# A change to a kernel

A Trainium2 kernel in raw Bass. Each change is traced through the code before it is run; then its result is given, and at the end why.

## The inputs

From the reference program:

~~~python
D_MODEL = 2048
BATCH = 1
SEQ = 256
DEPTH = 1
HEAD_DIM = 64
N_FOX_HEADS = 16
N_DIL_HEADS = 16
FOX_WIDTH = N_FOX_HEADS * HEAD_DIM
DIL_WIDTH = N_DIL_HEADS * HEAD_DIM
MIX_WIDTH = FOX_WIDTH + DIL_WIDTH
ROPE_THETA = 500000.0
ROPE_DIM = HEAD_DIM // 4
DILATED_PAIRS = ((128, 1), (512, 4), (2048, 16))
Q_BLOCK = 128
PEER_HEADS = 8
PEER_N_KEYS = 128
PEER_N_EXPERTS = PEER_N_KEYS * PEER_N_KEYS
PEER_KEY_DIM = 256
PEER_HALF = PEER_KEY_DIM // 2
PEER_TOPK = 16
PEER_TOKEN_BLOCK = 128
RMS_EPS = 1e-6
IN_COLS = 3 * FOX_WIDTH + N_FOX_HEADS + 3 * DIL_WIDTH
MIX_WIDTH_2 = D_MODEL
SWA_WIDTH = 3 * MIX_WIDTH_2 // 8
SWA_HEADS = SWA_WIDTH // HEAD_DIM
SWA_KV_HEADS = SWA_HEADS // 3
SWA_GROUP = SWA_HEADS // SWA_KV_HEADS
WINDOW = 128
SWA_BLOCK = 128
REL_BUCKETS = 32
REL_MAX_DIST = 128
GLA_WIDTH = 3 * MIX_WIDTH_2 // 8
GLA_HEADS = 4
GLA_DV = GLA_WIDTH // GLA_HEADS
GLA_DK = GLA_DV // 2
GLA_LOWRANK = 16
GLA_CHUNK = 64
GATE_NORMALIZER = 16.0
GATE_LOG_MIN = -1.0
def setup_inputs(seed=0):
    out = dict(first_inputs(seed))
    for name, value in second_inputs(seed + 1).items():
        if name != "x":
            out[name + "_2"] = value
    return out
def setup_inputs(seed=0):
    import zlib
    import numpy as np
    out = dict(_drawn_inputs(seed))
    spreads = {}
    factors = {'fox_out_gain': 4.153,
     'dil_out_gain': 3.711,
     'ffn_norm_gain': 22.267,
     'swa_sinks_2': 8.0,
     'gla_gate_b_2': 3.729,
     'gla_norm_2': 10.525,
     'sb_out_norm_2': 8.475,
     'swa_out_norm_2': 4.149,
     'norm_mlp_2': 2.997}
    for name, (base, spread) in spreads.items():
        noise = np.random.default_rng([zlib.crc32(name.encode()), seed]).standard_normal(out[name].shape)
        drawn = base * np.exp(spread * noise) if base else spread * noise
        out[name] = __import__('jax').numpy.asarray(drawn.astype(out[name].dtype))
    for name, factor in factors.items():
        out[name] = (out[name] * factor).astype(out[name].dtype)
    return out
~~~

## The kernel

This version passes the check below. Parts that the changes do not touch are left out, as marked.

~~~python
from contextlib import ExitStack
import numpy as np
import concourse.bass as bass
from concourse import mybir
ALU = mybir.AluOpType
ACT = mybir.ActivationFunctionType
F32 = mybir.dt.float32
F32R = mybir.dt.float32r
BF16 = mybir.dt.bfloat16
U32 = mybir.dt.uint32
AX = mybir.AxisListType.X
P = 128
S = 256
NT = S // P
D = 2048
KT = D // P
HD = 64
EPS = 1e-6
NEG = -1e30
SUB = 8
RING = 4
WIDE = 512
IN1 = 6160
FQ, FK, FV, FG, DQ, DK, DV = 0, 1024, 2048, 3072, 3088, 4112, 5136
FOX_H = DIL_H = 16
IN2 = 5136
AQ, AK, AV, BQ, BK, BV, BR, BL, CQ, CK, CV = 0, 768, 1024, 1280, 1664, 2048, 2816, 3584, 3600, 4112, 4624
SWA_H, SWA_G = 12, 3
GLA_H, GLA_K, GLA_V, GLA_R = 4, 96, 192, 16
SB_H = 8
PH, TOPK, NKEY = 8, 16, 128
# ... lines 32 to 38 stand in the diff
K_COLS = 1570
TW = 383
# ... lines 41 to 64 left out
        count = (dist >= 0) * ((dist <= 128) * 1.0 + (dist % 4 == 0) + (dist % 16 == 0))
# ... lines 66 to 83 left out
def build(nc, a, out):
    ctx = ExitStack()
    with ctx:
        def sb(name, shape, dt=F32, stack=ctx):
            return stack.enter_context(nc.sbuf_tensor(name, shape, dt))
        def sem(name):
            return ctx.enter_context(nc.semaphore(name))
        raw = sb("raw", [P, RING, 2 * WIDE])
        w_hi = sb("w_hi", [P, RING, 2 * WIDE], F32R)
        w_lo = sb("w_lo", [P, RING, 2 * WIDE], F32R)
# ... lines 94 to 99 stand in the diff
        proj2 = big[:, 0:NT * IN2].rearrange("p (t n) -> p t n", t=NT)
        mix = big[:, 12320:16416].rearrange("p (t n) -> p t n", t=NT)
        gain = big[:, 16416:18464]
        last_gain = big[:, 0:D]
        pq = big[:, 0:4096].rearrange("p (t n) -> p t n", t=NT)
        pqT = big[:, 4096:8192].rearrange("p (g s) -> p g s", g=16)
        skT = big[:, 8192:10240].rearrange("p (g n) -> p g n", g=16)
        sc = big[:, 10240:14336].rearrange("p (t g n) -> p t g n", t=NT, g=16)
        cand = big[:, 14336:16384]
        top_v = big[:, 0:512].rearrange("p (t g k) -> p t g k", t=NT, g=16)
        top_i = big[:, 512:1024].rearrange("p (t g k) -> p t g k", t=NT, g=16)
        top_f = big[:, 1024:1536].rearrange("p (t g k) -> p t g k", t=NT, g=16)
        best_v = big[:, 1536:1792].rearrange("p (t g k) -> p t g k", t=NT, g=PH)
        best_c = big[:, 1792:2048].rearrange("p (t g k) -> p t g k", t=NT, g=PH)
        rank = big[:, 2048:2560].rearrange("p (s t n) -> p s t n", s=2, t=NT)
        ranku = big[:, 2560:2816]
        chosen = big[:, 2816:3584].rearrange("p (s t n) -> p s t n", s=3, t=NT)
        gsum = big[:, 3584:3616].rearrange("p (s n) -> p s n", s=2)
        scr = big[:, 3616:3872]
        chosenT = big[:, 16416:17184].rearrange("p (s n) -> p s n", s=3)
        gates = big[:, 0:S * HALF_J].rearrange("p (s j) -> p j s", j=HALF_J)
        gates_w = big[:, 0:S * HALF_J]
        hid = big[:, 17184:18208].rearrange("p (t n) -> p t n", t=NT)
        with ExitStack() as part:
            x_hi = sb("x_hi", [P, KT, S], F32R, part)
            x_lo = sb("x_lo", [P, KT, S], F32R, part)
            a_hi = sb("a_hi", [P, KT, S], F32R, part)
# ... lines 127 to 135 stand in the diff
            probT = sb("probT", [P, 2, 3 * P], F32, part)
            hs = sb("hs", [P, 4, 5, 2], F32, part)
            fg = sb("fg", [P, 4, 2, 16], F32, part)
            cumT = sb("cumT", [16, 2, S], F32, part)
# ... lines 140 to 168 left out
            sbb = sb("sbb", [P, 4, 3 * P], F32, part)
            sb1 = sb("sb1", [P, 4, 3 * P], F32, part)
# ... lines 171 to 176 stand in the diff
            return kc[:, at:at + n]
        raw_loaded = [sem(f"raw_loaded{i}") for i in range(RING)]
        hi_made, lo_made, chunk_used = sem("hi_made"), sem("lo_made"), sem("chunk_used")
# ... lines 180 to 185 stand in the diff
        squared, var_made, rooted, normed = sem("squared"), sem("var_made"), sem("rooted"), sem("normed")
        x_turned, x_hi_made, x_lo_made = sem("x_turned"), sem("x_hi_made"), sem("x_lo_made")
        qk_turned, qk_copied, scored = sem("qk_turned"), sem("qk_copied"), sem("scored")
        max_made, exp_made, counted = sem("max_made"), sem("exp_made"), sem("counted")
        p_turned, p_copied, pv_made, head_out = sem("p_turned"), sem("p_copied"), sem("pv_made"), sem("head_out")
        gate_abs, gate_soft, gate_log = sem("gate_abs"), sem("gate_soft"), sem("gate_log")
        cum_made, cum_copied, roped = sem("cum_made"), sem("cum_copied"), sem("roped")
        act_step, dve_step, pool_step = sem("act_step"), sem("dve_step"), sem("pool_step")
        masks_made, rel_ready, rel_made, row_copied = sem("masks_made"), sem("rel_ready"), sem("rel_made"), sem("row_copied")
        pq_turned, pq_copied, sc_made, sc_copied = sem("pq_turned"), sem("pq_copied"), sem("sc_made"), sem("sc_copied")
        gate_diff, gate_exp, chosen_made = sem("gate_diff"), sem("gate_exp"), sem("chosen_made")
        ch_turned, ch_copied = sem("ch_turned"), sem("ch_copied")
        one1_made, is2_made, one2_made, g_summed, g_copied = sem("one1_made"), sem("is2_made"), sem("one2_made"), sem("g_summed"), sem("g_copied")
        bl_turned, bl_copied, gpre_made = sem("bl_turned"), sem("bl_copied"), sem("gpre_made")
        gla_abs, gla_soft, gla_log = sem("gla_abs"), sem("gla_soft"), sem("gla_log")
        gla_sum, gla_exp, gla_ops = sem("gla_sum"), sem("gla_exp"), sem("gla_ops")
        gla_dec, gla_decexp = sem("gla_dec"), sem("gla_decexp")
        gt_made, gt_copied, gs_made, gs_masked = sem("gt_made"), sem("gt_copied"), sem("gs_made"), sem("gs_masked")
        gd_made, state_made, go_made, go_copied = sem("gd_made"), sem("state_made"), sem("go_made"), sem("go_copied")
        sb_abs, sb_soft, sb_log, sb_sum = sem("sb_abs"), sem("sb_soft"), sem("sb_log"), sem("sb_sum")
        sb_add, sb_exp, sb_w = sem("sb_add"), sem("sb_exp"), sem("sb_w")
        br_exp, mixed2 = sem("br_exp"), sem("mixed2")
        out_stored = sem("out_stored")
# ... lines 209 to 215 stand in the diff
            acts += {"act": nb, "add": 0, "both": nb // 2}[kind]
            adds += {"act": 0, "add": nb, "both": nb // 2}[kind]
        all_blocks, all_acts, all_adds = blocks, acts, adds
        def after(name):
            b, x, y, nb = sections[name]
            kind = {"in1": (1, 0), "query": (1, 0), "in2": (1, 0), "out1": (0, 1), "out2": (0, 1)}.get(name, (.5, .5))
            return b + nb, x + int(nb * kind[0]), y + int(nb * kind[1])
        def bank(parity, t):
            return 2 * parity + t
        def over_blocks(eng, nb, block):
# ... lines 226 to 229 left out
                block(3, 1)
            else:
# ... lines 232 to 237 stand in the diff
        mix1_segs = [(0, 1024), (1024, 1024)]
        mix2_segs = [(0, 768)] + [(768 + GLA_V * i, GLA_V) for i in range(GLA_H)] + [(1536, 512)]
# ... lines 240 to 243 left out
        def _(sp):
            def load(B, c, src):
                q = SUB * B + c
                if not static(q) or q >= RING:
                    sp.wait_ge(lo_made, q - RING + 1)
                n = src.shape[1] * src.shape[2]
                sp.dma_start(raw[:, c % RING, 0:n], src.rearrange("p k n -> p (k n)")).then_inc(raw_loaded[c % RING], 16)
# ... lines 251 to 256 left out
            def rounds(name, first_round, count, w_in, w_out):
                b0 = sections[name][0]
                def one(r):
                    for i in range(8):
                        for c in range(SUB):
                            w = w_in if i < 4 else w_out
                            load(b0 + 8 * r + i, c, w[4 * (first_round + r) + i % 4, c])
                one(0)
                with sp.Fori(1, count) as r:
                    one(r)
# ... lines 267 to 274 stand in the diff
            sp.wait_ge(normed, NT * len(norms))
            sp.dma_start(out[0].rearrange("(t p) d -> p t d", p=P), h[:]).then_inc(out_stored, 16)
            sp.wait_ge(out_stored, 16)
        @block.gpsimd
        def _(pool):
            steps = [0]
            def step(ins):
                steps[0] += 1
                ins.then_inc(pool_step, 1)
                pool.wait_ge(pool_step, steps[0])
# ... lines 285 to 296 left out
            pool.wait_ge(chunk_used, SUB * after("query")[0])
            pool.dma_start(skT, a["peer_sub_keys"]).then_inc(small_loaded, 16)
            for half in range(2):
                base = 32 * half
                def batch(n, slot, half=half, base=base):
                    pool.wait_ge(is2_made, base + n + 1)
                    at = bass.ds(8 * n, 8)
# ... lines 304 to 315 stand in the diff
            step(nc.gpsimd.memset(gw[:], 0.0))
            step(nc.gpsimd.memset(blT[:], 0.0))
# ... lines 318 to 342 left out
        def split_hi(act, B, c, n):
            q = SUB * B + c
            act.wait_ge(raw_loaded[c % RING], 16 * (2 * B + c // RING + 1))
            if not static(q) or q >= RING:
                act.wait_ge(chunk_used, q - RING + 1)
            act.activation(w_hi[:, c % RING, 0:2 * n], raw[:, c % RING, 0:2 * n], ACT.Copy).then_inc(hi_made, 1)
        def split_lo(dve, B, c, n):
            q = SUB * B + c
            dve.wait_ge(hi_made, q + 1)
            nc.vector.tensor_tensor(w_lo[:, c % RING, 0:2 * n], raw[:, c % RING, 0:2 * n],
                                    w_hi[:, c % RING, 0:2 * n].bitcast(F32), ALU.subtract).then_inc(lo_made, 1)
        @block.scalar
        def _(act):
            steps = [0]
            def step(ins):
                steps[0] += 1
                ins.then_inc(act_step, 1)
                act.wait_ge(act_step, steps[0])
            def norm(k):
                src, _, segs = norms[k]
                if k in (0,):
                    act.wait_ge(x_loaded, 16)
# ... lines 365 to 371 stand in the diff
                    act.wait_ge(head_out, FOX_H + DIL_H + SWA_H + SB_H)
                    act.wait_ge(go_copied, GLA_H * NT)
# ... lines 374 to 403 left out
            def rounds(name, h0, count, func):
                b0 = sections[name][0]
                def one(r):
                    for i in range(8):
                        B = b0 + 8 * r + i
                        for c in range(SUB):
                            if c == 3 and 1 <= i <= 4:
                                act.wait_ge(chunk_used, SUB * B)
                                before = h0 + 4 * r + i - 1
                                if not static(before) or before > 0:
                                    act.wait_ge(hid_turned, before)
                                for t in range(NT):
                                    last = act.activation(hid[:, t], ps[:, bank((i - 1) % 2, t), :], func)
                                last.then_inc(copied_out, 1)
                            split_hi(act, B, c, WIDE)
                            if c == 4 and 2 <= i <= 4:
                                split_hidden(r, i - 2)
                            if c == 7 and i == 4:
# ... lines 422 to 430 stand in the diff
                one(0)
                with act.Fori(1, count) as r:
                    one(r)
# ... lines 434 to 474 left out
            for g in range(8):
                act.wait_ge(pq_turned, g + 1)
                act.activation(pqT[:, 2 * g:2 * g + 2, :].rearrange("p k s -> p (k s)"), ps[:, 4 + g % 2, :],
                               ACT.Copy).then_inc(pq_copied, 1)
            for n in range(8):
                t, g = n // 4, n % 4
# ... lines 481 to 503 stand in the diff
            act.wait_ge(row_copied, 1)
# ... lines 505 to 537 left out
            for n in range(SB_H + 4):
# ... lines 539 to 545 left out
                if 3 <= n <= SB_H + 2:
                    i = n - 3
                    act.wait_ge(sb_add, i + 1)
                    act.activation(sbw[:, i % 4], sbb[:, i % 4], ACT.Exp).then_inc(sb_exp, 1)
            norm(5)
            for t in range(NT):
                act.activation(proj2[:, t, BQ:BQ + 768], proj2[:, t, BR:BR + 768], ACT.Exp, scale=-1.0).then_inc(br_exp, 1)
            turn_hi(4)
# ... lines 554 to 560 stand in the diff
            V = nc.vector
            steps = [0]
            def step(ins):
                steps[0] += 1
                ins.then_inc(dve_step, 1)
                dve.wait_ge(dve_step, steps[0])
# ... lines 567 to 595 left out
            def add_block(B, parity, at):
                dve.wait_ge(chunk_used, SUB * (B + 1))
                for t in range(NT):
                    last = V.tensor_tensor(h[:, t, at * WIDE:(at + 1) * WIDE], ps[:, bank(parity, t), :],
                                           h[:, t, at * WIDE:(at + 1) * WIDE], ALU.add)
                last.then_inc(added_out, 1)
            def gemm(name, n, adds):
                b0, _, _, nb = sections[name]
                def blk(b, parity):
                    for c in range(SUB):
                        if c == 3 and adds and b > 0:
                            add_block(b0 + b - 1, 1 - parity, b - 1)
                        split_lo(dve, b0 + b, c, n)
# ... lines 609 to 622 stand in the diff
                    V.tensor_tensor(a_lo[:, 4 * i:4 * i + 4, :].rearrange("p k s -> p (k s)"), pair,
                                    a_hi[:, 4 * i:4 * i + 4, :].rearrange("p k s -> p (k s)").bitcast(F32),
                                    ALU.subtract).then_inc(hid_lo, 1)
                def one(r, first):
                    for i in range(8):
                        B = b0 + 8 * r + i
# ... lines 629 to 639 stand in the diff
                                rest(r, 3)
                one(0, True)
                with dve.Fori(1, count) as r:
                    one(r, False)
                add_block(b0 + 8 * count - 1, 1, 3)
# ... lines 645 to 727 left out
            gemm("query", WIDE, False)
            def best(v, i, vals, work):
                step(V.max(v[:, 0:8], vals))
                V.max_index(i[:, 0:8].bitcast(U32), v[:, 0:8], vals)
# ... lines 732 to 797 stand in the diff
            gemm("in2", N2, False)
            dve.wait_ge(copied_out, after("in2")[1])
# ... lines 800 to 890 left out
            for t in range(NT):
# ... lines 892 to 894 left out
                step(V.reciprocal(e, e))
                step(V.tensor_tensor(e, e, r, ALU.mult))
                V.tensor_tensor(mix[:, t, 768:1536], mix[:, t, 768:1536], e, ALU.mult).then_inc(mixed2, 1)
            turn_lo(4)
# ... lines 899 to 905 stand in the diff
            mm = pe.matmul
            def turn(k, due):
                due()
                for g in range(8):
                    if g >= 2 or k > 0:
                        pe.wait_ge(x_lo_made, 8 * k + g - 1)
                    for kk in range(2):
                        for t in range(NT):
                            at = 2 * g + kk
# ... lines 915 to 917 left out
            def chunk(B, parity, c, n, hi, lo):
                pe.wait_ge(lo_made, SUB * B + c + 1)
                for kk in range(2):
                    k = 2 * c + kk
                    wh = w_hi[:, c % RING, kk * n:kk * n + n]
                    wl = w_lo[:, c % RING, kk * n:kk * n + n]
                    for t in range(NT):
                        o = ps[:, bank(parity, t), 0:n]
                        xh, xl = hi[:, k, t * P:t * P + P], lo[:, k, t * P:t * P + P]
                        mm(o, xh, wh, start=(k == 0), stop=False)
                        mm(o, xh, wl, start=False, stop=False)
                        last = mm(o, xl, wh, start=False, stop=(k == KT - 1))
                last.then_inc(chunk_used, 1)
# ... lines 931 to 1045 left out
            for g in range(8):
                if g >= 2:
                    pe.wait_ge(pq_copied, g - 1)
                for kk in range(2):
                    for t in range(NT):
                        at = 2 * g + kk
# ... lines 1052 to 1055 left out
            for n in range(8):
                t, g = n // 4, n % 4
                if n >= 2:
                    pe.wait_ge(sc_copied, n - 1)
                for j in range(4):
# ... lines 1061 to 1089 stand in the diff
            turn(3, lambda: pe.wait_ge(normed, NT * 5))
            gemm("in2", 3, N2, "act")
            pe.wait_ge(copied_out, after("in2")[1])
# ... lines 1093 to 1151 left out
            for n in range(SB_H + 6):
# ... lines 1153 to 1164 left out
                if 3 <= n <= SB_H + 2:
# ... lines 1166 to 1173 left out
                    mm(o[:, S:3 * P], KC(K_SUF), l1[:, S:3 * P], start=True, stop=True).then_inc(sb_sum, 1)
                if 5 <= n <= SB_H + 4:
                    i = n - 5
                    at = CV + HD * i
                    pv(i1 + i, sb_w, i + 1, sbw[:, i % 4], proj2[:, 0, at:at + HD], proj2[:, 1, at:at + HD])
            turn(4, lambda: pe.wait_ge(mixed2, NT))
# ... lines 1180 to 1186 stand in the diff
def kernel(**inputs):
    import concourse.bacc as _bacc
# ... lines 1189 to 1215 left out
~~~

## The check

Each version is built for the chip and then run in the instruction-level simulator with its race detector on. The run must end, and the outputs must be finite and agree with the reference within bounds. A version can fail by a data race, a semaphore race, a deadlock, NaN or inf, wrong values, a read of memory that it has not written, or a refusal by the build. The simulator fills memory that was never written with NaN and refuses most reads of bytes that still belong to an earlier tile.

## Change 1, to the kernel above

~~~diff
--- before.py
+++ after.py
@@ -32,7 +32,7 @@
 HALF_J = 64
 N1, NB1 = 440, 14
 N2, NB2 = 428, 12
-ROUNDS_HALF, MLP_ROUNDS = 4, 4
+PEER_ROUNDS, MLP_ROUNDS = 8, 4
 C_IDENT, C_IOTA = 0, 128
 K_UTRI, K_ONES, K_SUF, K_GTRI, K_GBLK, K_COS, K_SIN, K_HALF, K_MASK, K_COUNT, K_STRICT = (
     0, 128, 256, 384, 512, 640, 656, 672, 674, 1058, 1442)
@@ -94,6 +94,7 @@
         h = sb("h", [P, NT, D])
         fix = sb("fix", [P, 256])
         ident_b = sb("ident_b", [P, P], BF16)
+        back = sb("back", [P, NT, WIDE])
         stats = sb("stats", [P, 4, 16])
         big = sb("big", [P, 18464])
         proj1 = big[:, 0:NT * IN1].rearrange("p (t n) -> p t n", t=NT)
@@ -127,9 +128,9 @@
             a_lo = sb("a_lo", [P, KT, S], F32R, part)
         with ExitStack() as part:
             sb("beside", [P, 2 * KT * S], F32, part)
-            one1 = sb("one1", [P, 2, 8, P], F32, part)
-            is2 = sb("is2", [P, 2, 8, HALF_J], F32, part)
-            one2 = sb("one2", [P, 2, 8, HALF_J], F32, part)
+            one1 = sb("one1", [P, 4, 8, P], F32, part)
+            is2 = sb("is2", [P, 4, 8, HALF_J], F32, part)
+            one2 = sb("one2", [P, 4, 8, HALF_J], F32, part)
         with ExitStack() as part:
             qkT = sb("qkT", [HD, 2, 2 * S], F32, part)
             prob = sb("prob", [P, 2, 3 * P], F32, part)
@@ -171,6 +172,7 @@
         ps = ctx.enter_context(nc.psum_tensor("ps", [P, 8, 512], F32))
         ps_flat = ps[:].rearrange("p b n -> p (b n)")
         rel_rows = nc.dram_tensor("rel_rows", (SWA_H, P, TW + 1), F32, kind="Internal").ap()
+        hid_rows = nc.dram_tensor("hid_rows", (4 * PEER_ROUNDS, P, NT * WIDE), F32, kind="Internal").ap()
         ident = fix[:, C_IDENT:C_IDENT + P]
         iota = fix[:, C_IOTA:C_IOTA + P]
         def KC(at, n=P):
@@ -180,6 +182,7 @@
         copied_out, added_out = sem("copied_out"), sem("added_out")
         hid_turned, hid_full = sem("hid_turned"), sem("hid_full")
         hid_hi, hid_lo = sem("hid_hi"), sem("hid_lo")
+        spilled, reloaded = sem("spilled"), sem("reloaded")
         fix_loaded, kc_loaded, x_loaded = sem("fix_loaded"), sem("kc_loaded"), sem("x_loaded")
         gain_loaded, small_loaded, stats_set = sem("gain_loaded"), sem("small_loaded"), sem("stats_set")
         rows_stored, bias_loaded = sem("rows_stored"), sem("bias_loaded")
@@ -209,7 +212,7 @@
         sections = {}
         blocks = acts = adds = 0
         for name, nb, kind in (("in1", NB1, "act"), ("out1", 4, "add"), ("query", 4, "act"),
-                               ("peer0", 8 * ROUNDS_HALF, "both"), ("peer1", 8 * ROUNDS_HALF, "both"),
+                               ("peer", 8 * PEER_ROUNDS, "both"),
                                ("in2", NB2, "act"), ("out2", 4, "add"), ("mlp", 8 * MLP_ROUNDS, "both")):
             sections[name] = (blocks, acts, adds, nb)
             blocks += nb
@@ -232,6 +235,9 @@
                 with eng.Fori(0, nb // 2 - 1) as i:
                     block(2 * i + 2, 0)
                     block(2 * i + 3, 1)
+        GATES_AT = {0: 74, 1: 4}
+        def batches_at(half, pos):
+            return [m for m in range(32) if GATES_AT[half] + 3 * m // 2 == pos]
         def static(v):
             return isinstance(v, int)
         whole = [(0, D)]
@@ -267,8 +273,23 @@
             gemm("in1", a["w_in"])
             gemm("out1", a["w_out"])
             gemm("query", a["peer_query"])
-            rounds("peer0", 0, ROUNDS_HALF, a["peer_down"], a["peer_up"])
-            rounds("peer1", ROUNDS_HALF, ROUNDS_HALF, a["peer_down"], a["peer_up"])
+            b0 = sections["peer"][0]
+            def phase(up, nd, nu):
+                for i in range(4):
+                    for c in range(SUB):
+                        w = a["peer_up"][4 * nu + i, c] if up else a["peer_down"][4 * nd + i, c]
+                        load(b0 + 4 * (nd + nu) + i, c, w)
+            with sp.Fori(0, 4) as r:
+                phase(False, r, 0)
+            with sp.Fori(0, 2) as r:
+                phase(True, r + 4, r)
+                phase(False, r + 4, r + 1)
+            with sp.Fori(0, 2) as r:
+                phase(True, 6, r + 2)
+            with sp.Fori(0, 2) as r:
+                phase(False, r + 6, 4)
+            with sp.Fori(0, 4) as r:
+                phase(True, 8, r + 4)
             gemm("in2", a["w_in_2"])
             gemm("out2", a["w_out_2"])
             rounds("mlp", 0, MLP_ROUNDS, a["w_mlp_in_2"], a["w_mlp_out_2"])
@@ -304,12 +325,10 @@
                     nc.gpsimd.tensor_tensor(
                         one2[:, slot], is2[:, slot],
                         chosenT[:, 2, at].unsqueeze(2).to_broadcast([P, 8, HALF_J]), ALU.mult).then_inc(one2_made, 1)
-                batch(0, 0)
-                batch(1, 1)
-                with pool.Fori(0, 15) as i:
-                    batch(2 * i + 2, 0)
-                    batch(2 * i + 3, 1)
-            pool.wait_ge(added_out, after("peer1")[2])
+                with pool.Fori(0, 8) as i:
+                    for slot in range(4):
+                        batch(4 * i + slot, slot)
+            pool.wait_ge(added_out, after("peer")[2])
             spread(gain, a["final_norm_gain"]).then_inc(gain_loaded, 16)
             pool.wait_ge(normed, NT * 4)
             spread(gain, a["norm_mix_2"][0]).then_inc(gain_loaded, 16)
@@ -365,7 +384,7 @@
                 if k in (1,):
                     act.wait_ge(head_out, FOX_H + DIL_H)
                 if k in (2, 3, 6, 7):
-                    act.wait_ge(added_out, after({2: "out1", 3: "peer1", 6: "out2", 7: "mlp"}[k])[2])
+                    act.wait_ge(added_out, after({2: "out1", 3: "peer", 6: "out2", 7: "mlp"}[k])[2])
                 if k == 4:
                     act.wait_ge(normed, NT * 4)
                 if k == 5:
@@ -422,9 +441,8 @@
                                 split_hidden(r, 3)
                 def split_hidden(r, i):
                     pair = ps[:, 4 + 2 * (i % 2):6 + 2 * (i % 2), :].rearrange("p b n -> p (b n)")
-                    if func == ACT.Relu:
-                        act.wait_ge(hid_turned, h0 + 4 * r + i + 1)
-                        act.activation(pair, pair, ACT.Square).then_inc(hid_full, 1)
+                    act.wait_ge(hid_turned, h0 + 4 * r + i + 1)
+                    act.activation(pair, pair, ACT.Square).then_inc(hid_full, 1)
                     act.wait_ge(hid_full, h0 + 4 * r + i + 1)
                     act.activation(a_hi[:, 4 * i:4 * i + 4, :].rearrange("p k s -> p (k s)"), pair,
                                    ACT.Copy).then_inc(hid_hi, 1)
@@ -481,23 +499,85 @@
                 act.wait_ge(sc_made, n + 1)
                 act.activation(sc[:, t, 4 * g:4 * g + 4, :].rearrange("p g n -> p (g n)"), ps[:, 6 + n % 2, :],
                                ACT.Copy).then_inc(sc_copied, 1)
-            act.wait_ge(gate_diff, 1)
-            act.activation(big[:, 1536:1792], big[:, 1536:1792], ACT.Exp).then_inc(gate_exp, 1)
-            for s in range(3):
-                act.wait_ge(ch_turned, s + 1)
-                act.activation(chosenT[:, s, :], ps[:, s, 0:S], ACT.Copy).then_inc(ch_copied, 1)
-            for half in range(2):
-                base = 32 * half
-                def batch(n, slot, base=base, half=half):
-                    act.wait_ge(g_summed, base + n + 1)
-                    act.activation(gates_w[:, bass.ds(8 * HALF_J * n, 8 * HALF_J)], ps[:, 6 + slot, :],
-                                   ACT.Copy).then_inc(g_copied, 1)
-                if half:
-                    act.wait_ge(hid_full, 4 * ROUNDS_HALF)
-                with act.Fori(0, 16) as i:
-                    batch(2 * i, 0)
-                    batch(2 * i + 1, 1)
-                rounds(f"peer{half}", 4 * ROUNDS_HALF * half, ROUNDS_HALF, ACT.Gelu_apprx_tanh)
+            b0, c0, _, _ = sections["peer"]
+            def spill(n):
+                act.wait_ge(copied_out, c0 + n + 1)
+                act.dma_start(hid_rows[n], hid.rearrange("p t n -> p (t n)")).then_inc(spilled, 16)
+            def reload(n):
+                act.wait_ge(spilled, 16 * (n + 1))
+                if not static(n) or n > 0:
+                    act.wait_ge(hid_turned, n)
+                act.dma_start(back[:].rearrange("p t n -> p (t n)"), hid_rows[n]).then_inc(reloaded, 16)
+            def split_gated(n, pair):
+                act.wait_ge(hid_full, n + 1)
+                act.activation(a_hi[:, 4 * pair[0]:4 * pair[0] + 4, :].rearrange("p k s -> p (k s)"),
+                               ps[:, pair[1]:pair[1] + 2, :].rearrange("p b n -> p (b n)"), ACT.Copy).then_inc(hid_hi, 1)
+            def copy_gates(half, n):
+                act.wait_ge(g_summed, 32 * half + n + 1)
+                act.activation(gates_w[:, 8 * HALF_J * n:8 * HALF_J * (n + 1)], ps[:, 6 + n % 2, :], ACT.Copy).then_inc(g_copied, 1)
+            def phase(up, nd, nu, prev_up, fill_next, extra=None, more=True):
+                for i in range(4):
+                    for c in range(SUB):
+                        if c == 3 and not (prev_up if i == 0 else up) and not (static(nd) and nd == 0 and i == 0):
+                            n = 4 * nd + i - 1
+                            act.wait_ge(chunk_used, SUB * (b0 + 4 * (nd + nu) + i))
+                            if not static(n) or n > 0:
+                                act.wait_ge(spilled, 16 * n)
+                            for t in range(NT):
+                                last = act.activation(hid[:, t], ps[:, bank((i - 1) % 2, t), :], ACT.Gelu_apprx_tanh)
+                            last.then_inc(copied_out, 1)
+                            spill(n)
+                        split_hi(act, b0 + 4 * (nd + nu) + i, c, WIDE)
+                        if i == 3 and fill_next:
+                            f = 4 * (nu + 1 if up else nu)
+                            if c == 5:
+                                reload(f + 1)
+                            if c == 6:
+                                split_gated(f, (0, 4))
+                            if c == 7:
+                                reload(f + 2)
+                        if i == 0 and up:
+                            f = 4 * nu
+                            if c == 0:
+                                split_gated(f + 1, (1, 6))
+                            if c == 1:
+                                reload(f + 3)
+                            if c == 2:
+                                split_gated(f + 2, (2, 4))
+                            if c == 3 and more:
+                                reload(f + 4)
+                            if c == 4:
+                                split_gated(f + 3, (3, 6))
+                        if extra:
+                            extra(SUB * i + c)
+            def beside(base, half):
+                def extra(pos):
+                    pos += base
+                    if half == 0 and pos == 12:
+                        reload(0)
+                    if half == 0 and pos == 56:
+                        act.wait_ge(gate_diff, 1)
+                        act.activation(big[:, 1536:1792], big[:, 1536:1792], ACT.Exp).then_inc(gate_exp, 1)
+                    if half == 0 and pos == 71:
+                        for s in range(3):
+                            act.wait_ge(ch_turned, s + 1)
+                            act.activation(chosenT[:, s, :], ps[:, 4 + s // 2, S * (s % 2):S * (s % 2) + S], ACT.Copy).then_inc(ch_copied, 1)
+                    for n in batches_at(half, pos - 4):
+                        copy_gates(half, n)
+                return extra
+            for r in range(4):
+                phase(False, r, 0, False, r == 3, beside(32 * r, 0))
+            with act.Fori(0, 2) as r:
+                phase(True, r + 4, r, False, False)
+                phase(False, r + 4, r + 1, True, True)
+            phase(True, 6, 2, False, True)
+            phase(True, 6, 3, True, False)
+            for r in range(2):
+                phase(False, 6 + r, 4, r == 0, r == 1, beside(32 * r, 1))
+            phase(True, 8, 4, False, True)
+            with act.Fori(0, 2) as r:
+                phase(True, 8, r + 5, True, True)
+            phase(True, 8, 7, True, False, more=False)
             norm(3)
             act.wait_ge(rel_made, 1)
             act.activation(relrow[:], ps[0:SWA_H, 0, 0:TW + 1], ACT.Copy).then_inc(row_copied, 1)
@@ -554,7 +634,7 @@
             gemm("out2", WIDE, None)
             norm(6)
             turn_hi(5)
-            rounds("mlp", 8 * ROUNDS_HALF, MLP_ROUNDS, ACT.Relu)
+            rounds("mlp", 4 * PEER_ROUNDS, MLP_ROUNDS, ACT.Relu)
             norm(7)
         @block.vector
         def _(dve):
@@ -609,14 +689,8 @@
                 over_blocks(dve, nb, blk)
                 if adds:
                     add_block(b0 + nb - 1, 1, nb - 1)
-            def rounds(name, h0, count, table):
+            def rounds(name, h0, count):
                 b0 = sections[name][0]
-                def fill(r, i):
-                    if not table:
-                        return
-                    dve.wait_ge(hid_turned, h0 + 4 * r + i + 1)
-                    pair = ps[:, 4 + 2 * (i % 2):6 + 2 * (i % 2), :].rearrange("p b (k s) -> p (b k) s", s=S)
-                    V.tensor_tensor(pair, pair, gates[:, bass.ds(16 * r + 4 * i, 4), :], ALU.mult).then_inc(hid_full, 1)
                 def rest(r, i):
                     dve.wait_ge(hid_hi, h0 + 4 * r + i + 1)
                     pair = ps[:, 4 + 2 * (i % 2):6 + 2 * (i % 2), :].rearrange("p b n -> p (b n)")
@@ -629,11 +703,7 @@
                         for c in range(SUB):
                             if c == 3 and (i >= 5 or (i == 0 and not first)):
                                 add_block(B - 1, (i - 1) % 2, (i - 5) % 4 if i else 3)
-                            if c == 7 and i == 4:
-                                fill(r, 3)
                             split_lo(dve, B, c, WIDE)
-                            if c == 3 and 2 <= i <= 4:
-                                fill(r, i - 2)
                             if c == 4 and 2 <= i <= 4:
                                 rest(r, i - 2)
                             if c == 7 and i == 4:
@@ -732,66 +802,135 @@
                 step(V.match_replace(work, v[:, 0:8], vals, -3.0e38))
                 step(V.max(v[:, 8:16], work))
                 step(V.max_index(i[:, 8:16].bitcast(U32), v[:, 8:16], work))
-            for t in range(NT):
-                for g in range(16):
-                    if g % 4 == 0:
-                        dve.wait_ge(sc_copied, 4 * t + g // 4 + 1)
-                    best(top_v[:, t, g], top_i[:, t, g], sc[:, t, g, :], scr[:, 0:NKEY])
-            step(V.tensor_copy(big[:, 1024:1536], big[:, 512:1024].bitcast(U32)))
-            for t in range(NT):
+            def best_keys(t, g):
+                if g % 4 == 0:
+                    dve.wait_ge(sc_copied, 4 * t + g // 4 + 1)
+                best(top_v[:, t, g], top_i[:, t, g], sc[:, t, g, :], scr[:, 0:NKEY])
+            def all_sums(t):
                 sums = cand.rearrange("p (g a b) -> p g a b", g=PH, a=TOPK)
                 for g in range(PH):
                     last = V.tensor_tensor(sums[:, g], top_v[:, t, 2 * g].unsqueeze(2).to_broadcast([P, TOPK, TOPK]),
-                                    top_v[:, t, 2 * g + 1].unsqueeze(1).to_broadcast([P, TOPK, TOPK]), ALU.add)
+                                           top_v[:, t, 2 * g + 1].unsqueeze(1).to_broadcast([P, TOPK, TOPK]), ALU.add)
                 step(last)
-                for g in range(PH):
-                    best(best_v[:, t, g], best_c[:, t, g], cand[:, 256 * g:256 * g + 256], scr)
-            code = big[:, 1792:2048].bitcast(U32)
-            step(V.tensor_scalar(ranku.bitcast(U32), code, 4, None, ALU.logical_shift_right))
-            step(V.tensor_copy(big[:, 2048:2304], ranku.bitcast(U32)))
-            step(V.tensor_scalar(ranku.bitcast(U32), code, 15, None, ALU.bitwise_and))
-            step(V.tensor_copy(big[:, 2304:2560], ranku.bitcast(U32)))
-            for s in range(2):
-                for t in range(NT):
-                    hot = cand.rearrange("p (n k) -> p n k", k=TOPK)
+            def best_pairs(t, g):
+                best(best_v[:, t, g], best_c[:, t, g], cand[:, 256 * g:256 * g + 256], scr)
+            bv = big[:, 1536:1792].rearrange("p (g k) -> p g k", k=TOPK)
+            def ranks():
+                step(V.tensor_copy(big[:, 1024:1536], big[:, 512:1024].bitcast(U32)))
+                code = big[:, 1792:2048].bitcast(U32)
+                step(V.tensor_scalar(ranku.bitcast(U32), code, 4, None, ALU.logical_shift_right))
+                step(V.tensor_copy(big[:, 2048:2304], ranku.bitcast(U32)))
+                step(V.tensor_scalar(ranku.bitcast(U32), code, 15, None, ALU.bitwise_and))
+                step(V.tensor_copy(big[:, 2304:2560], ranku.bitcast(U32)))
+                step(V.tensor_copy(gsum[:, 0, :].unsqueeze(2), bv[:, :, 0:1]))
+                V.tensor_tensor(bv, bv, gsum[:, 0, :].unsqueeze(2).to_broadcast([P, 16, TOPK]), ALU.subtract).then_inc(gate_diff, 1)
+            def look_up(s, t, part):
+                hot = cand.rearrange("p (n k) -> p n k", k=TOPK)
+                if part == 0:
                     step(V.tensor_tensor(hot, rank[:, s, t].unsqueeze(2).to_broadcast([P, P, TOPK]),
                                          iota[:, 0:TOPK].unsqueeze(1).to_broadcast([P, P, TOPK]), ALU.is_equal))
+                if part == 1:
                     for g in range(PH):
                         hg = hot[:, TOPK * g:TOPK * g + TOPK, :]
                         last = V.tensor_tensor(hg, hg, top_f[:, t, 2 * g + s].unsqueeze(1).to_broadcast([P, TOPK, TOPK]), ALU.mult)
                     step(last)
+                if part == 2:
                     step(V.tensor_reduce(chosen[:, s, t], hot, AX, ALU.add))
-            bv = big[:, 1536:1792].rearrange("p (g k) -> p g k", k=TOPK)
-            step(V.tensor_copy(gsum[:, 0, :].unsqueeze(2), bv[:, :, 0:1]))
-            V.tensor_tensor(bv, bv, gsum[:, 0, :].unsqueeze(2).to_broadcast([P, 16, TOPK]), ALU.subtract).then_inc(gate_diff, 1)
-            dve.wait_ge(gate_exp, 1)
-            step(V.tensor_reduce(gsum[:, 0, :], bv, AX, ALU.add))
-            step(V.reciprocal(gsum[:, 1, :], gsum[:, 0, :]))
-            V.tensor_tensor(chosen[:, 2].rearrange("p t (g k) -> p (t g) k", k=TOPK), bv,
-                            gsum[:, 1, :].unsqueeze(2).to_broadcast([P, 16, TOPK]), ALU.mult).then_inc(chosen_made, 1)
-            for half in range(2):
-                base = 32 * half
-                if half == 0:
+            def softmax_gates():
+                dve.wait_ge(gate_exp, 1)
+                step(V.tensor_reduce(gsum[:, 0, :], bv, AX, ALU.add))
+                step(V.reciprocal(gsum[:, 1, :], gsum[:, 0, :]))
+                V.tensor_tensor(chosen[:, 2].rearrange("p t (g k) -> p (t g) k", k=TOPK), bv,
+                                gsum[:, 1, :].unsqueeze(2).to_broadcast([P, 16, TOPK]), ALU.mult).then_inc(chosen_made, 1)
+            def search(pos):
+                if pos < 32:
+                    best_keys(pos // 16, pos % 16)
+                elif pos < 50:
+                    t, g = divmod(pos - 32, 9)
+                    all_sums(t) if g == 0 else best_pairs(t, g - 1)
+                elif pos == 50:
+                    ranks()
+                elif pos < 63:
+                    n = pos - 51
+                    look_up(n // 6, n // 3 % 2, n % 3)
+                elif pos == 63:
+                    softmax_gates()
+            def batch(half, n):
+                if half == 0 and n == 0:
                     dve.wait_ge(ch_copied, 3)
-                else:
-                    dve.wait_ge(chunk_used, SUB * after("peer0")[0])
-                def batch(n, slot, base=base, half=half):
-                    if half or not static(n) or n >= 2:
-                        dve.wait_ge(g_summed, base + n - 1)
-                    V.tensor_tensor(one1[:, slot], iota.unsqueeze(1).to_broadcast([P, 8, P]),
-                                    chosenT[:, 0, bass.ds(8 * n, 8)].unsqueeze(2).to_broadcast([P, 8, P]),
-                                    ALU.is_equal).then_inc(one1_made, 1)
-                    V.tensor_tensor(is2[:, slot],
-                                    iota[:, HALF_J * half:HALF_J * half + HALF_J].unsqueeze(1).to_broadcast([P, 8, HALF_J]),
-                                    chosenT[:, 1, bass.ds(8 * n, 8)].unsqueeze(2).to_broadcast([P, 8, HALF_J]),
-                                    ALU.is_equal).then_inc(is2_made, 1)
-                batch(0, 0)
-                batch(1, 1)
-                with dve.Fori(0, 15) as i:
-                    batch(2 * i + 2, 0)
-                    batch(2 * i + 3, 1)
-                dve.wait_ge(g_copied, base + 32)
-                rounds(f"peer{half}", 4 * ROUNDS_HALF * half, ROUNDS_HALF, True)
+                if half == 1 and n == 0:
+                    dve.wait_ge(chunk_used, SUB * (b0 + 40))
+                if half or n >= 4:
+                    dve.wait_ge(g_summed, 32 * half + n - 3)
+                at = slice(8 * n, 8 * n + 8)
+                V.tensor_tensor(one1[:, n % 4], iota.unsqueeze(1).to_broadcast([P, 8, P]),
+                                chosenT[:, 0, at].unsqueeze(2).to_broadcast([P, 8, P]), ALU.is_equal).then_inc(one1_made, 1)
+                V.tensor_tensor(is2[:, n % 4],
+                                iota[:, HALF_J * half:HALF_J * half + HALF_J].unsqueeze(1).to_broadcast([P, 8, HALF_J]),
+                                chosenT[:, 1, at].unsqueeze(2).to_broadcast([P, 8, HALF_J]), ALU.is_equal).then_inc(is2_made, 1)
+            b0 = sections["peer"][0]
+            def fill(n, g, local):
+                dve.wait_ge(hid_turned, n + 1)
+                pair = ps[:, 4 + 2 * (g % 2):6 + 2 * (g % 2), :].rearrange("p b (k s) -> p (b k) s", s=S)
+                V.tensor_tensor(pair, pair, gates[:, bass.ds(16 * local + 4 * g, 4), :], ALU.mult).then_inc(hid_full, 1)
+            def rest(n, g):
+                dve.wait_ge(hid_hi, n + 1)
+                pair = ps[:, 4 + 2 * (g % 2):6 + 2 * (g % 2), :].rearrange("p b n -> p (b n)")
+                V.tensor_tensor(a_lo[:, 4 * g:4 * g + 4, :].rearrange("p k s -> p (k s)"), pair,
+                                a_hi[:, 4 * g:4 * g + 4, :].rearrange("p k s -> p (k s)").bitcast(F32),
+                                ALU.subtract).then_inc(hid_lo, 1)
+            def phase(up, nd, nu, prev_up, fill_next, half, extra=None):
+                for i in range(4):
+                    B = b0 + 4 * (nd + nu) + i
+                    for c in range(SUB):
+                        if c == 3 and (prev_up if i == 0 else up):
+                            add_block(B - 1, (i - 1) % 2, (i - 1) % 4)
+                        split_lo(dve, B, c, WIDE)
+                        if i == 3 and fill_next:
+                            f = nu + 1 if up else nu
+                            if c == 5:
+                                fill(4 * f, 0, f - 4 * half)
+                            if c == 6:
+                                rest(4 * f, 0)
+                            if c == 7:
+                                fill(4 * f + 1, 1, f - 4 * half)
+                        if i == 0 and up:
+                            if c == 0:
+                                rest(4 * nu + 1, 1)
+                            if c == 1:
+                                fill(4 * nu + 2, 2, nu - 4 * half)
+                            if c == 2:
+                                rest(4 * nu + 2, 2)
+                            if c == 3:
+                                fill(4 * nu + 3, 3, nu - 4 * half)
+                            if c == 4:
+                                rest(4 * nu + 3, 3)
+                        if extra:
+                            extra(SUB * i + c)
+            def beside(base, half):
+                def extra(pos):
+                    pos += base
+                    if half == 0:
+                        search(pos)
+                    for n in batches_at(half, pos):
+                        batch(half, n)
+                    if half == 0 and pos == 124 or half == 1 and pos == 60:
+                        dve.wait_ge(g_copied, 32 * half + 32)
+                return extra
+            for r in range(4):
+                phase(False, r, 0, False, r == 3, 0, beside(32 * r, 0))
+            with dve.Fori(0, 2) as r:
+                phase(True, r + 4, r, False, False, 0)
+                phase(False, r + 4, r + 1, True, True, 0)
+            phase(True, 6, 2, False, True, 0)
+            phase(True, 6, 3, True, False, 0)
+            for r in range(2):
+                phase(False, 6 + r, 4, r == 0, r == 1, 1, beside(32 * r, 1))
+            phase(True, 8, 4, False, True, 1)
+            with dve.Fori(0, 2) as r:
+                phase(True, 8, r + 5, True, True, 1)
+            phase(True, 8, 7, True, False, 1)
+            add_block(b0 + 63, 1, 3)
             norm(3)
             norm(4)
             turn_lo(3)
@@ -899,7 +1038,7 @@
             gemm("out2", WIDE, True)
             norm(6)
             turn_lo(5)
-            rounds("mlp", 8 * ROUNDS_HALF, MLP_ROUNDS, False)
+            rounds("mlp", 4 * PEER_ROUNDS, MLP_ROUNDS)
             norm(7)
         @block.tensor
         def _(pe):
@@ -1061,29 +1200,73 @@
                     last = mm(ps[:, 6 + n % 2, j * P:j * P + P], pqT[:, 4 * g + j, t * P:t * P + P], skT[:, 4 * g + j, :],
                               start=True, stop=True)
                 last.then_inc(sc_made, 1)
-            pe.wait_ge(chosen_made, 1)
-            for s in range(3):
-                for t in range(NT):
-                    last = pe.transpose(ps[:, s, t * P:t * P + P], chosen[:, s, t], ident)
-                last.then_inc(ch_turned, 1)
-            for half in range(2):
-                base = 32 * half
-                def batch(n, slot, base=base, half=half):
-                    pe.wait_ge(one1_made, base + n + 1)
-                    pe.wait_ge(one2_made, base + n + 1)
-                    if half or not static(n) or n >= 2:
-                        pe.wait_ge(g_copied, base + n - 1)
-                    for j in range(8):
-                        last = mm(ps[:, 6 + slot, HALF_J * j:HALF_J * (j + 1)], one1[:, slot, j, :], one2[:, slot, j, :],
-                                  start=True, stop=True)
-                    last.then_inc(g_summed, 1)
-                batch(0, 0)
-                batch(1, 1)
-                with pe.Fori(0, 15) as i:
-                    batch(2 * i + 2, 0)
-                    batch(2 * i + 3, 1)
-                pe.wait_ge(g_copied, base + 32)
-                rounds(f"peer{half}", 4 * ROUNDS_HALF * half, ROUNDS_HALF)
+            pe.wait_ge(sc_copied, 8)
+            b0, c0, d0, _ = sections["peer"]
+            def turn_chosen():
+                pe.wait_ge(chosen_made, 1)
+                for s in range(3):
+                    for t in range(NT):
+                        last = pe.transpose(ps[:, 4 + s // 2, S * (s % 2) + t * P:S * (s % 2) + t * P + P], chosen[:, s, t], ident)
+                    last.then_inc(ch_turned, 1)
+            def batch(half, n):
+                pe.wait_ge(one1_made, 32 * half + n + 1)
+                pe.wait_ge(one2_made, 32 * half + n + 1)
+                if half == 1 and n == 0:
+                    pe.wait_ge(hid_lo, 16)
+                if half or n >= 2:
+                    pe.wait_ge(g_copied, 32 * half + n - 1)
+                for j in range(8):
+                    last = mm(ps[:, 6 + n % 2, HALF_J * j:HALF_J * (j + 1)], one1[:, n % 4, j, :], one2[:, n % 4, j, :],
+                              start=True, stop=True)
+                last.then_inc(g_summed, 1)
+            def turn_back(n, g):
+                pe.wait_ge(reloaded, 16 * (n + 1))
+                if not static(n) or n >= 2:
+                    pe.wait_ge(hid_lo, n - 1)
+                for jj in range(4):
+                    for t in range(NT):
+                        last = pe.transpose(ps[:, 4 + 2 * (g % 2) + jj // 2, (jj % 2) * S + t * P:(jj % 2) * S + t * P + P],
+                                            back[:, t, jj * P:jj * P + P], ident)
+                last.then_inc(hid_turned, 1)
+            def phase(up, nd, nu, prev_up, fill_next, extra=None):
+                for i in range(4):
+                    if (prev_up if i < 2 else up):
+                        pe.wait_ge(added_out, d0 + 4 * nu + i - 1)
+                    elif static(nd) and nd == 0 and i < 2:
+                        pe.wait_ge(copied_out, c0)
+                    else:
+                        pe.wait_ge(copied_out, c0 + 4 * nd + i - 1)
+                    for c in range(SUB):
+                        if up and i == 0 and c % 2 == 0:
+                            pe.wait_ge(hid_lo, 4 * nu + c // 2 + 1)
+                        chunk(b0 + 4 * (nd + nu) + i, i % 2, c, WIDE, a_hi if up else x_hi, a_lo if up else x_lo)
+                        if i == 3 and fill_next and c % 2:
+                            turn_back(4 * (nu + 1 if up else nu) + c // 2, c // 2)
+                        if extra:
+                            extra(SUB * i + c)
+            def beside(base, half):
+                def extra(pos):
+                    pos += base
+                    if half == 0 and pos == 67:
+                        turn_chosen()
+                    for n in batches_at(half, pos + 1):
+                        batch(half, n)
+                    if half == 0 and pos == 124 or half == 1 and pos == 60:
+                        pe.wait_ge(g_copied, 32 * half + 32)
+                return extra
+            for r in range(4):
+                phase(False, r, 0, False, r == 3, beside(32 * r, 0) if r > 1 else None)
+            with pe.Fori(0, 2) as r:
+                phase(True, r + 4, r, False, False)
+                phase(False, r + 4, r + 1, True, True)
+            phase(True, 6, 2, False, True)
+            phase(True, 6, 3, True, False)
+            for r in range(2):
+                phase(False, 6 + r, 4, r == 0, r == 1, beside(32 * r, 1))
+            phase(True, 8, 4, False, True)
+            with pe.Fori(0, 2) as r:
+                phase(True, 8, r + 5, True, True)
+            phase(True, 8, 7, True, False)
             pe.wait_ge(rel_ready, 1)
             pe.wait_ge(small_loaded, 16 * 7)
             mm(ps[0:SWA_H, 0, 0:TW + 1], rel[:], buck[:], start=True, stop=True).then_inc(rel_made, 1)
@@ -1180,7 +1363,7 @@
             gemm("out2", 4, WIDE, "add")
             turn(5, lambda: pe.wait_ge(normed, NT * 7))
             pe.wait_ge(x_lo_made, 48)
-            rounds("mlp", 8 * ROUNDS_HALF, MLP_ROUNDS)
+            rounds("mlp", 4 * PEER_ROUNDS, MLP_ROUNDS)
 def blocks_of(w, n):
     k, m = w.shape
     return w.reshape(k // 256, 2, P, m // n, n).transpose(3, 0, 2, 1, 4)
~~~

### Trace

1. Hunks in order.
 - Constants: `PEER_ROUNDS = 8`.
 - `back` [P,2,512] is added. `one1`, `is2` and `one2` grow from 2 to 4 slots.
 - New DRAM `hid_rows` and semaphores `spilled`, `reloaded`.
 - Sections: one `peer` of 64 blocks.
 - `batches_at`: static places for gate batches.
 - SP: the load order becomes phases.
 - Pool: batches go through 4 slots; the wait is renamed to `peer`.
 - ACT: `split_hidden` keeps the square case only. New `spill`, `reload`, `split_gated`, `copy_gates`; `chosenT` now comes from banks 4 and 5.
 - DVE: search and batches are spread over positions; `fill`/`rest` move into `phase`.
 - PE: `turn_chosen`, `batch`, `turn_back`, `phase`.
 - The mlp call takes `4 * PEER_ROUNDS`.

2. Space, in bytes per partition. Permanent: raw, w_hi, w_lo, h 4×16384 = 65536; fix 1024; ident_b 256; back 4096; stats 256; big 73856. The sum is 145024. The x/a part is 4×16384 = 65536, giving 210560. The second part is beside 32768 + one1 16384 + is2 8192 + one2 8192 = 65536, the same. The SBUF page of the Trainium skill gives about 208 KiB (212992) usable, so both fit. The attention part is partly left out, so its total cannot be formed.

3. Overlay: `one1` lies on `a_hi`; `is2` and `one2` lie on `a_lo`. Does a batch meet a live `a_hi`? In half 0, batches run at positions 74 to 120 of down phases, which read `x_hi`, `x_lo`. `split_gated(0)` waits `hid_full` 1, from `fill(0)` at DVE position 125, after DVE's `wait_ge(g_copied, 32)` at 124. In half 1, DVE waits `chunk_used, SUB * (b0 + 40)` before batch 0, past the last up chunk of nu=3. Both are closed.

4. Block numbers. SP gives 4·(nd+nu): down 0..3; up(4,0)=4, down(4,1)=5, up(5,1)=6, down(5,2)=7; up(6,2)=8, up(6,3)=9; down(6,4), (7,4)=10, 11; up(8,4..7)=12..15. ACT, DVE and PE use the same pairs. Every round is used once.

5. PE bank reuse. Down, i=2: `copied_out >= c0+4*nd+1`, so block 4nd is copied. Up after down, i=0: c0+4nd-1, so block 4nd-2 is copied. After up: `added_out >= d0+4*nu+i-1`, so for i=0 the add of 4nu-2 is done. Parity matches `(i-1) % 2` in ACT and DVE. ACT's Gelu after an up phase is skipped by `prev_up`, and DVE adds instead.

6. Deadlock around a fill. PE `turn_back(f+3)` at c=7 waits `reloaded` f+4, which ACT issues in the next block at c=1. To reach it, `split_hi` c=1 needs chunk 5 used, which is earlier on PE. `split_gated(f+1)` needs `fill(f+1)` (DVE, c=7), needing `hid_turned` f+2, which is PE's c=3. `turn_back(f+3)` also waits `hid_lo` f+2: `rest(f+1)` at DVE c=0 of the next block, needing `hid_hi` f+2 from ACT c=0. No cycle. Later, PE at c=6 waits `hid_lo` 4nu+4; `rest` is at DVE c=4, whose `split_hi` needs chunk 0. This also runs.

7. Does `split_gated` overwrite `a_hi` still in use when up follows up? At i=3, c=6, rows 0..3 are rewritten; they belong to chunks 0 and 1. ACT's `split_hi` there waited for chunk 2. Rows 4..7 at next c=0: chunk 4 waited. Rows 8..11 at c=2: chunk 6. Rows 12..15 at c=4: next chunk 0. All covered.

8. Spill and reload. The Gelu for n waits `spilled, 16 * n`, so one spill is in flight at a time and `hid` is not overwritten early. `reload(n)` waits `spilled` 16(n+1) and `hid_turned` n, so `back` is free and the counts cannot be met by mixed increments. `reload(0)` at position 12 follows `spill(0)` at 11.

9. Search. Positions 0..31 keys, 32..49 sums and pairs, 50 ranks, 51..62 look-ups, 63 softmax. `top_f` and `rank` are written at 50 before 51. ACT's Exp at 56 waits `gate_diff`; the look-ups do not touch 1536:1792. Gate copies overwrite `big` from column 0 only after batch 0, which follows `ch_copied` 3. Closed.

10. `turn_chosen` in PSUM. PE writes `ps[:, 4 + s // 2, S * (s % 2) + ...]`: s=0 goes to bank 4, columns 0..255; s=1 to bank 4, columns 256..511; s=2 to bank 5. Each s ends in `last.then_inc(ch_turned, 1)`. ACT does `act.wait_ge(ch_turned, s + 1)` and then reads. For s=0 it waits for 1 only. Does anything hold ACT's read of bank 4 until PE has finished s=1? PE issues the s=1 transposes straight after s=0, with no wait on `ch_copied`. ACT's neighbour, `split_hi` at 71, waits for chunk 67, which PE runs before `turn_chosen`. So ACT may read bank 4, all quadrants, while PE writes bank 4. The removed lines used `ps[:, s, ...]`, one bank per s. The PSUM page states that a TensorE write and a ScalarE read in one bank × quadrant collide even on disjoint columns. Nothing orders these two. This is an unordered bank conflict.

11. `turn_back(1, 1)` writes banks 6 and 7 at position 123. PE's `wait_ge(g_copied, 32)` stands at 124, after it. Batch 31 waited only for `g_copied` 30, so copies 30 (bank 6) and 31 (bank 7) are not awaited directly. `turn_back` waits `reloaded` 32; ACT issues that DMA at 125, after issuing both copies. The PSUM page says the sequencer waits for dispatch, not completion, and no line between waits for those copies. This is a second, weaker gap. In half 1 the copies end at position 54, before `split_hi` 59, which chunk 59 needs, so that one is covered.

12. Weighing. Phase order, slots, spill counts and overlays close. Two PSUM orderings do not: bank 4 between s=0's copy and s=1's transposes, met first at positions 67 to 71, and banks 6 and 7 near 123. Values would likely agree if timing kept them apart, so the forecast is a bank conflict reported as a data race. Some doubt remains over whether the overlap falls close enough to be flagged.

Verdict before the run: it fails with a data race (chance of passing: 36 in 100).

### Result

The version failed with a data race.

~~~text
PsumBankConflict: PSUM bank conflict (core 0): Activation READ(ps) and the earlier PE WRITE(ps) both use PSUM bank 4, partitions 0-31, and nothing orders them: the earlier instruction is PE instruction #3607 and engine Activation is only synchronized with PE instructions through #3605.
Prior Instruction I-14585 :  PE Matmult out=[dt.float32@ps_set+2432:[[4096, 128], [1, 128]]] in=[dt.float32@fix_set:[[256, 128], [1, 128]], dt.float32@big_set+3200:[[18464, 128], [1, 128]]] start_tensor_calc=True stop_tensor_calc=True is_transpose=True tile_size=(128, 128) tile_position=(0, 0)  update:S[ch_turned]++1
Current Instruction I-4000 : ACT Activation wait:S[ch_turned]>=1 out=[dt.float32@big_set+16416:[[18464, 128], [1, 256]]] in=[dt.float32@ps_set+2048:[[4096, 128], [1, 256]], 0, 1, 0] func=ActivationFunctionType.Copy  update:S[ch_copied]++1
~~~

## Trying a fix

Step 10 found it: ACT I-4000, released by `ch_turned` at 1, reads bank 4 (PE #3605) while PE #3607, the s=1 transpose, writes it. ACT must await all three increments. Step 11's gap, PE's `g_copied` wait at 124 after `turn_back` at 123, is mended too.

~~~diff
--- before.py
+++ after.py
@@ -561,5 +561,5 @@
                     if half == 0 and pos == 71:
                         for s in range(3):
-                            act.wait_ge(ch_turned, s + 1)
+                            act.wait_ge(ch_turned, 3)
                             act.activation(chosenT[:, s, :], ps[:, 4 + s // 2, S * (s % 2):S * (s % 2) + S], ACT.Copy).then_inc(ch_copied, 1)
                     for n in batches_at(half, pos - 4):
@@ -1252,5 +1252,5 @@
                     for n in batches_at(half, pos + 1):
                         batch(half, n)
-                    if half == 0 and pos == 124 or half == 1 and pos == 60:
+                    if half == 0 and pos == 122 or half == 1 and pos == 60:
                         pe.wait_ge(g_copied, 32 * half + 32)
                 return extra
~~~

All six transposes now finish before ACT reads bank 4, and PE waits for none of those copies, so no cycle arises. The wait at 122 precedes the writes to banks 6 and 7. Copy 31 stands at ACT position 124, whose `split_hi` needs only chunk 120, and its sums are issued at PE position 119, so that wait can be met. No space changes. A race in a later phase, hidden so far, is the main remaining risk. Chance of passing: 77 in 100.

The patched version passed the check.

The pass confirms the cure of the reported conflict. The second hunk was not tested alone, and the patched version was not run on a chip. "(PE #3605)" is the sync point, not the read. "All three increments" over-orders s=0 and s=1: 2 suffices for bank 4, so their overlap with s=2 is given up. "Waits for none" fails at batch 0, through `ch_copied` 3. "Only chunk 120" omits `raw_loaded`.

## Why change 1 failed

The rule is in the message and on the Trainium skill's PSUM page: a TensorE write and a ScalarE read that are in one bank × quadrant at the same time collide even at disjoint columns, with status 1004 and mostly wrong reads. A chip run would be exposed (not run).

The removed code had the same per-s wait, but `ps[:, s, ...]` gave each s its own bank, so a count that covered only its own columns was enough there.

The trace in hindsight. Step 10 decided it, and the message confirms the pair that it named.

Step 11's second gap was not reported in the first run. The code supports it: copy 31 stands at ACT position 124, after the `split_hi` on which chunk 123 rests, and the reload at 125 does not wait for the copies to complete. The patched version has PE's wait at 122. It leaves the wait of half 1 at 60, which agrees with step 11: chunk 59 orders those copies before `turn_back`.

Step 12's doubt whether the overlap falls close enough is settled for the checker: it objects to missing order. Step 2 left the attention part's total open.

To carry over. When a change packs several PSUM results that used separate banks into one bank, check that each read of that bank is ordered against every TensorE write into the same bank and quadrant. Either the read waits for the write, or the write waits until the read has completed. A wait for the write of the reader's own columns alone does not give that order against TensorE writes into the bank that come after it. The same holds for any two of TensorE, ScalarE and VectorE.
